# Hybrid decoder block: dilated attention, state-space mixer, gated feed-forward, caches

A Trainium2 kernel in Tile, and a series of changes to it. Each change is traced through the code, then its result is given.

The kernel runs one block over 1032 token columns, 1024 prompt and 8 decode tokens, with features on 128 partitions in eight blocks. Each large product splits both operands into a rounded `F32R` part and a remainder, and `unit` accumulates three matmuls per 128 rows in one PSUM tile. The feed-forward output is summed over four groups of hidden tiles: the first three groups collect in `fac`, and the last adds its product, takes the squares, normalises with `finish` or a closing sum, adds the residual `hres` and stores `yT` in the three column chunks of `CL`. Hidden tiles rotate over twelve `tx` slots and sixteen `act` slots, and `hres` reuses eight of the `tx` slots. Semaphores and slot waits are generated from the tile accesses, while `behind` only fixes an issue order.

## The inputs

The reference program's inputs, by name, type and shape:

~~~text
x_prompt: float32 [1, 1024, 1024]
x_sample: float32 [8, 1, 1024]
cache_kv_w128: float32 [1, 8, 128, 2, 8, 64]
cache_kv_w512: float32 [1, 8, 512, 2, 8, 64]
cache_kv_w2048: float32 [1, 8, 2048, 2, 8, 64]
state_conv: float32 [1, 8, 3, 1536]
state_ssm: float32 [1, 8, 16, 64, 128]
norm_mix_pre: float32 [1, 1024]
norm_mix_post: float32 [1, 1024]
norm_ffn_pre: float32 [1, 1024]
norm_ffn_post: float32 [1, 1024]
w_in: float32 [1, 1024, 7184]
w_out: float32 [1, 1536, 1024]
conv_w: float32 [1, 4, 1536]
conv_b: float32 [1, 1536]
dt_bias: float32 [1, 16]
a_log: float32 [1, 16]
d_skip: float32 [1, 16]
ssd_norm_w: float32 [1, 1024]
w_ffn_in: float32 [1, 1024, 5632]
w_ffn_out: float32 [1, 2816, 1024]
~~~

## The kernel

This version passes the check below. Parts that the changes do not touch are left out, as marked.

~~~python
from contextlib import ExitStack, contextmanager
import numpy as np
import concourse.bass as bass
import concourse.tile as tile
from concourse import mybir
F32 = mybir.dt.float32
F32R = mybir.dt.float32r
AF = mybir.ActivationFunctionType
ALU = mybir.AluOpType
AX = mybir.AxisListType
PSUM = bass.MemoryType.PSUM
DRAM = bass.MemoryType.DRAM
P = 128
D = 1024
S = 1024
NB = 8
T = S + NB
KT = D // P
CW = T // 3
CH = [(i * CW, (i + 1) * CW) for i in range(3)]
CL = [(0, 388), (388, 776), (776, T)]
LW = 388
GAP = ((1, 1, 3), (1, 1, 4), (2, 4, 8))
HID = 2816
HT = HID // P
NG = 3
WIN = (128, 512, 2048)
DIL = (1, 4, 16)
PKW = tuple(min(w, S) for w in WIN)
HP = 4
PAST = 2048
EPS = 1e-6
HB = T // 4
CACHE = ((4, 0), (4, 1), (4, 2), (5, 0), (5, 2), (6, 1), (7, 0), (7, 2))
RATE = (0.35, 0.43)
NEG = -1e30
SCALE = 0.125
PC_NORM = 0
PC_CW = PC_NORM + 5 * 8
PC_CB = PC_CW + 48
PC_DS = PC_CB + 12
PC_N = PC_DS + 8
MIX_PRE, MIX_POST, FFN_PRE, FFN_POST, SSD_NORM = range(5)
def trunk(tc, a, o):
# ... lines 45 to 47 left out
    def prio(kind):
        old, tc.cur_priority = tc.cur_priority, ctr[kind]
        yield
        ctr[kind], tc.cur_priority = tc.cur_priority, old
    es = ExitStack()
    def pool(stack, name, bufs=1, space=None, side=None):
        kw = {}
        if space is not None:
            kw["space"] = space
        if side is not None:
            kw["side"] = side
        return stack.enter_context(tc.tile_pool(name=name, bufs=bufs, **kw))
# ... lines 60 to 71 left out
    def dtile(name, shape):
        return dram.tile(shape, F32, name=name)
    def side_ps(name="sp"):
        return pss.tile([P, 512], F32, tag="sp", name=name)
    def att_ps(name="ap"):
        p = {"sps": psa, "nps": psn}.get(name, pst)
        return p.tile([P, 512], F32, tag="ap", name=name)
# ... lines 79 to 96 left out
    def after(ins, first):
        tc.add_manual_dep(ins.ins, first.ins.name,
                          mybir.DependencyInfo(mybir.DependencyClass.Sync, mybir.DependencyReason.DATA),
                          reason="order")
    def behind(ins, prev):
        tc.add_manual_dep(ins.ins, prev.ins.name,
                          mybir.DependencyInfo(mybir.DependencyClass.NoSync, mybir.DependencyReason.DATA),
                          reason="order")
    def next_copy(ins):
        pace[1] += pace[0]
        if copies and pace[1] >= 1:
            pace[1] -= 1
            d, s = copies.pop()
            after(nc.sync.dma_start(out=d, in_=s), ins)
    ident = const.tile([P, P], F32, name="ident")
    ones = const.tile([P, P], F32, name="ones")
    par = const.tile([P, PC_N], F32, name="par")
    dat = const.tile([P, HP * NB], F32, name="dat")
    epst = const.tile([P, 1], F32, name="epst")
    def nw(which, k):
        c = PC_NORM + which * 8 + k
        return par[:, c:c + 1]
    nload = [0]
    def load_w(src, cols, share=False, kind="w"):
        with prio(kind):
            wr = wrp.tile([P, 1024], F32, tag="wr", name="wr")
            wh = whp.tile([P, 1024], F32R, tag="wh", name="wh")
            wl = wlp.tile([P, 1024], F32R, tag="wl", name="wl")
            nc.sync.dma_start(out=wr[:, :cols], in_=src)
            nload[0] += 1
            if nload[0] == 1:
                for q in range(4):
                    qs = slice(q * 256, (q + 1) * 256)
                    nc.gpsimd.tensor_scalar(out=wh[:, qs], in0=wr[:, qs], scalar1=1.0, scalar2=0.0, op0=ALU.mult,
                                            op1=ALU.add)
                    nc.gpsimd.tensor_tensor(out=wl[:, qs], in0=wr[:, qs], in1=wh[:, qs], op=ALU.subtract)
            elif share == 2:
                nc.scalar.copy(wh[:, :cols], wr[:, :cols])
                nc.gpsimd.tensor_tensor(out=wl[:, :cols], in0=wr[:, :cols], in1=wh[:, :cols], op=ALU.subtract)
            elif share and nload[0] % 2:
                nc.scalar.copy(wh[:, :cols], wr[:, :cols])
                nc.vector.tensor_tensor(out=wl[:, :cols], in0=wr[:, :cols], in1=wh[:, :cols], op=ALU.subtract)
            else:
                nc.scalar.copy(wh[:, :cols], wr[:, :cols])
                nc.vector.tensor_tensor(out=wl[:, :cols], in0=wr[:, :cols], in1=wh[:, :cols], op=ALU.subtract)
        return wh, wl
    def unit(ps, w, hs, ls, c, ch=CH):
        wh, wl = w
        c0, c1 = ch[c]
        n = len(hs)
        with prio("main"):
            for k in range(n):
                ws = slice(k * P, (k + 1) * P)
                for j, (x, y) in enumerate(((wh, hs[k]), (wl, hs[k]), (wh, ls[k]))):
                    last = nc.tensor.matmul(ps, x[:, ws], y[:, c0:c1], start=(k == 0 and j == 0),
                                            stop=(k == n - 1 and j == 2))
        return last
    gpools = [psg]
    ngp = [0]
    def gps(name="g", cw=CW):
        q = gpools[ngp[0] % len(gpools)]
        ngp[0] += 1
        if q is psg:
            return q.tile([P, 512], F32, tag="g", name=name)[:, :cw]
        return q.tile([P, 512], F32, tag="sp" if q is pss else "ap", name=name)[:, :cw]
    def gemm(src, cols, hs, ls, evac, cc=(0, 1, 2), share=False, ends=None):
        w = load_w(src, cols, share)
        for c in cc:
            ps = gps()
            last = unit(ps, w, hs, ls, c)
            if ends:
                ends[0][ends[1], c] = last
            with prio("evac"):
                next_copy(evac(c, ps))
        return last
    def rms(src_ps, dst):
        nc.scalar.activation(out=dst, in_=src_ps, func=AF.Sqrt, bias=epst, scale=1.0 / D)
        nc.vector.reciprocal(dst, dst)
# ... lines 175 to 181 left out
    xh = [actp.tile([P, T], F32R, tag="act", name=f"xh{k}") for k in range(KT)]
    xl = [actp.tile([P, T], F32R, tag="act", name=f"xl{k}") for k in range(KT)]
    with ExitStack() as ps0:
        xp = pool(ps0, "xp", 3, side="left")
        sp = pool(ps0, "sqp", 3, side="left")
        for c, (c0, c1) in enumerate(CH):
            xc = xp.tile([P, KT, CW], F32, tag="xc", name="xc")
            with prio("evac"):
                ssq = side_ps("ssq")
                for k in range(KT):
                    nc.sync.dma_start(out=xc[:, k], in_=a["xT"][k, :, c0:c1])
                    sq = sp.tile([P, CW], F32, tag="sq", name="sq")
                    nc.scalar.activation(out=sq, in_=xc[:, k], func=AF.Square)
                    nc.tensor.matmul(ssq[:, :CW], ones, sq, start=(k == 0), stop=(k == KT - 1))
                r = sp.tile([P, CW], F32, tag="r", name="r")
# ... lines 197 to 206 left out
    def scaled(dst, ps, c, r):
        c0, c1 = CH[c]
        return nc.vector.tensor_tensor(out=dst, in0=ps, in1=r[:dst.shape[0], c0:c1], op=ALU.mult)
# ... lines 210 to 233 left out
    cos = rc.tile([P, T], F32, name="cos")
    sin = rc.tile([P, T], F32, name="sin")
    mask = ac.tile([P, 2 * P], F32, name="mask")
    mask2 = ac.tile([P, P], F32, name="mask2")
    dec = [const.tile([P, NG, HP, NB], F32, name=f"dec{i}") for i in range(3)]
    mx = ac.tile([P, NG, 8, 8], F32, name="mx")
    ngm = ac.tile([P, NG, 8, 8], F32, name="ngm")
    den = ac.tile([P, NG, 8, 8], F32, name="den")
# ... lines 242 to 251 left out
    tri = sc.tile([P, P], F32, name="tri")
    dtb = sc.tile([P, 144], F32, name="dtb")
    alog = sc.tile([P, 144], F32, name="alog")
    wdt = rawp.tile([P, KT, 16], F32, tag="raw", name="wdt")
    wdth = sc.tile([P, KT, 32], F32R, name="wdth")
    cst = sc.tile([P, 12, NB, 3], F32, name="cst")
    xd = sc.tile([P, 12, NB], F32, name="xd")
    cd_ = sc.tile([P, 12, NB], F32, name="cdc")
    ct_ = sc.tile([P, 12, NB], F32, name="ctc")
    pcv = sc.tile([P, 12, 3], F32, name="pcv")
# ... lines 262 to 267 left out
    def cw(m, j):
        c = PC_CW + m * 4 + j
        return par[:, c:c + 1]
    for m in range(12):
        xb = swpp.tile([P, 3 + T], F32, tag="swp", name="xb")
        with prio("evac"):
            nc.gpsimd.memset(xb[:, 0:3], 0.0)
        def ev(c, ps, xb=xb):
            c0, c1 = CH[c]
            return nc.scalar.copy(xb[:, 3 + c0:3 + c1], ps)
# ... lines 278 to 290 left out
        with prio("side"):
            cv = rawp.tile([P, T], F32, tag="raw", name="cv")
# ... lines 293 to 307 left out
        def bc8(x):
            return x.unsqueeze(2).to_broadcast([P, 12, NB])
# ... lines 310 to 321 left out
    dtT = rawp.tile([32, T], F32, tag="raw", name="dtT")
# ... lines 323 to 336 left out
    def small(name, n=144):
        return sc.tile([P, n], F32, name=name)
    with prio("side"):
# ... lines 340 to 373 left out
        cst_sb = csp.tile([16, 8, P], F32, tag="e", name="cst_sb")
# ... lines 375 to 383 left out
        for i, src in ((0, dt), (1, s1)):
            dex = csp.tile([NB, 16, 64], F32, tag="e", name="dex")
# ... lines 386 to 390 left out
        ddt = sc.tile([P, 2, KT, NB], F32, name="ddt")
        nc.vector.tensor_copy(ddt.rearrange("p i k b -> p (i k b)"), dtp[:, :P])
        dtx = sc.tile([P, KT, NB], F32, name="dtx")
# ... lines 394 to 396 left out
        bcr = sc.tile([32, P], F32, name="bcr")
        nc.vector.tensor_copy(bcr, btp[:32, :P])
        nc.sync.dma_start(out=bcr_d, in_=bcr)
        yd = sc.tile([P, KT, NB], F32, name="yd")
    def ssm_decode(g, hf):
        bs = slice(hf * 4, hf * 4 + 4)
        bcb = []
        for j in (g, 2 + g):
            t = xgp.tile([P, 4, P], F32, tag="xg", name="bd")
# ... lines 406 to 410 left out
        for k in range(g * 4, g * 4 + 4):
            hs = sdp.tile([P, 4, P], F32, tag="xdt", name="hs")
            tm = sdp.tile([P, 4, P], F32, tag="xdd", name="tm", bufs=1)
# ... lines 414 to 422 left out
    hst = sc.tile([P, 2, 512], F32, name="hst")
    def ssd(c, g):
        ts = slice(c * P, (c + 1) * P)
        hc = slice(c * 16 + g * 8, c * 16 + g * 8 + 8)
        def b64(x):
            return x[:, hc].unsqueeze(2).to_broadcast([P, 8, 64])
        def v64(x):
            return x.rearrange("p (h x) -> p h x", h=8)
        xg = xgp.tile([P, 4, P], F32, tag="xg", name="xg")
        nc.sync.dma_start(out=xg, in_=xs_d[g * 4:g * 4 + 4, :, ts].rearrange("q p t -> p q t"))
        bg = xgp.tile([P, 2, P], F32, tag="bg", name="bg")
        nc.sync.dma_start(out=bg, in_=bc_d.rearrange("(i g) p t -> g p i t", g=2)[g][:, :, ts])
        e = csp.tile([P, 8, P], F32, tag="e", name="e")
# ... lines 436 to 441 left out
        xdt = sdp.tile([P, 512], F32, tag="xdt", name="xdt")
        xdd = sdp.tile([P, 512], F32, tag="xdd", name="xdd", bufs=1)
# ... lines 444 to 448 left out
        gm = sdp.tile([P, P], F32, tag="gm", name="gm")
        bt = sdp.tile([P, P], F32, tag="bt", name="bt")
        nc.vector.tensor_tensor(out=gm, in0=gb[:, 0:P], in1=tri, op=ALU.mult)
        nc.scalar.copy(bt, gb[:, P:2 * P])
        if c:
            eb = sdp.tile([P, 4, P], F32, tag="eb", name="eb")
# ... lines 455 to 487 left out
    with prio("side"):
# ... lines 489 to 494 left out
        t8 = sc.tile([P, KT, NB], F32, name="t8")
# ... lines 496 to 500 left out
    def perm(x, g, j):
        if g == 0:
            return x[:, j * P:(j + 1) * P]
        if g == 1:
            r, m = j // 2, j % 2
            return x[:, 0:S].rearrange("p (i r) -> p r i", r=4)[:, r, m * P:(m + 1) * P]
        return x[:, j * P:(j + 1) * P]
    def porder(x, g):
        d = DIL[g]
        if d == 1:
            return x[:, 0:S]
        return x[:, 0:S].rearrange("p (i r) -> p r i", r=d)
    def pview(x, g):
        d = DIL[g]
        if d == 1:
            return x[:, 0:S]
        return x[:, 0:S].rearrange("p (r i) -> p r i", r=d)
    def proj_raw(mt):
        rw = rawp.tile([P, T], F32, tag="raw", name="rw")
        def ev(c, ps, rw=rw):
            c0, c1 = CH[c]
            return nc.scalar.copy(rw[:, c0:c1], ps)
        gemm(a["w_in"][mt], 1024, xh, xl, ev)
        return rw
    def do_v(g, hp):
        rw = proj_raw(g * 12 + 8 + hp)
        with prio("side"):
            nc.sync.dma_start(out=o[f"pv{g}"][hp], in_=rw[:, S - PKW[g]:S])
            nc.vector.tensor_copy(dec[2][:, g, hp], rw[:, S:T])
            vt = vtp.tile([P, 8, P], F32, tag="vt", name="vt")
            if g == 2:
                vp = swpp.tile([P, 3 + T], F32, tag="swp", name="vp")
# ... lines 533 to 541 left out
    def do_qk(g, hp, which):
        rw = proj_raw(g * 12 + 4 * which + hp)
        with prio("side"):
            sw = swpp.tile([P, 3 + T], F32, tag="swp", name="sw")
# ... lines 546 to 551 left out
            qr = qp.tile([P, S], F32, tag="qr", name="qr")
# ... lines 553 to 561 left out
    def attend(g, hp, qr, kr, vt):
        nh = nhp.tile([P, S], F32, tag="nh", name="nh")
        for j in range(8):
# ... lines 565 to 579 left out
            sm = smp.tile([P, 2, 2 * P], F32, tag="sm", name="sm")
# ... lines 581 to 599 left out
            pt = ptp.tile([P, 4, P], F32, tag="pt", name="pt")
# ... lines 601 to 621 left out
    def pattern(g):
# ... lines 623 to 628 left out
        with prio("side"):
            stt = ac.tile([P, 8, 16], F32, name=f"stt{g}")
# ... lines 631 to 648 left out
    with prio("side"):
        bones = dcp.tile([P, 2], F32, name="bones")
# ... lines 651 to 653 left out
        prod = dcp.tile([P, NG, HP * NB], F32, name="prod")
        sal = dcp.tile([32, 2, NG, 129], F32, name="sal")
    def dec_scores(g):
        nc.vector.tensor_tensor(out=prod[:, g], in0=dec[0][:, g].rearrange("p h b -> p (h b)"),
                                in1=dec[1][:, g].rearrange("p h b -> p (h b)"), op=ALU.mult)
        rows = dcp.tile([NB, 3, 512], F32, tag="rows", name="rows")
# ... lines 660 to 666 left out
        scs = dcp.tile([P, 2, HP, NB], F32, tag="scs", name=f"scs{g}")
        for b in range(NB):
            kt = ckp.tile([P, 512], F32, tag="kv", name="kt")
            nc.sync.dma_start(out=kt, in_=a[f"cache{g}"][b].rearrange("(k r) c -> r k c", r=DIL[g])[0, :, 0:512])
            qb = qbp.tile([P, 512], F32, tag="qb", name="qb")
# ... lines 672 to 689 left out
    with prio("side"):
        dec_scores(2)
        dmx = dcp.tile([32, 2], F32, name="dmx")
        dde = dcp.tile([32, 2], F32, name="dde")
# ... lines 694 to 706 left out
        for g in range(NG):
            pn = dcp.tile([32, 2, 64], F32, name=f"pn{g}")
# ... lines 709 to 715 left out
        dpt = const.tile([P, NG, 2, 32], F32, name="dpt")
        nc.vector.tensor_copy(dpt.rearrange("p g h x -> p (g h x)"), pnp[:, P:P + 192])
        dnv = const.tile([P, NG, HP * NB], F32, name="dnv")
# ... lines 719 to 731 left out
    QT = 256
    cvp = pool(rst, "cvp", 6, side="right")
    ah = cap.tile([P, HP, T], F32R, name="ah")
    al = cap.tile([P, HP, T], F32R, name="al")
    with prio("late"):
        sn = []
        for g in range(NG):
            t = cap.tile([P, 8, 16], F32, name=f"sn{g}")
            nc.sync.dma_start(out=t, in_=st_d[g].rearrange("(n i) f -> i n f", i=P))
            sn.append(t)
        mm = cap.tile([P, 8, 8], F32, name="mm")
        md = cap.tile([P, 8, 8], F32, name="md")
        mt_ = cap.tile([P, 8, 8], F32, name="mt_")
# ... lines 745 to 747 left out
        for g in range(NG):
            t = cap.tile([P, 8, 8], F32, name=f"wg{g}")
            nc.vector.tensor_tensor(out=t, in0=sn[g][:, :, 0:8], in1=mm, op=ALU.subtract)
            nc.scalar.activation(out=t, in_=t, func=AF.Exp, scale=SCALE)
            wg.append(t)
            if g == 0:
                nc.vector.tensor_tensor(out=md, in0=t, in1=sn[g][:, :, 8:16], op=ALU.mult)
# ... lines 755 to 758 left out
        wo = cap.tile([P, NG, 8, 8], F32, name="wo")
        wtp = side_ps("wtp")
        for g in range(NG):
            nc.vector.tensor_tensor(out=wo[:, g].rearrange("p h n -> p n h"), in0=wg[g], in1=md, op=ALU.mult)
            nc.tensor.transpose(wtp[:64, g * P:(g + 1) * P], wo[:, g].rearrange("p h n -> p (h n)"), ident)
        wts = cap.tile([64, NG, P], F32, name="wts")
        nc.scalar.copy(wts.rearrange("r g t -> r (g t)"), wtp[:64, :NG * P])
        nc.sync.dma_start(out=w_d.rearrange("g h (n t) -> (h n) g t", t=P), in_=wts)
        for q in range(S // QT):
            for hp in range(HP):
                qs = slice(q * QT, (q + 1) * QT)
                nt = mgp.tile([P, NG, QT], F32, tag="nt", name="nt")
                nc.sync.dma_start(out=nt, in_=n_d[:, hp, :, qs].rearrange("g p t -> p g t"))
                wt = mgp.tile([P, NG, QT], F32, tag="wt", name="wt")
                for h in range(2):
                    nc.sync.dma_start(out=wt[h * 64:(h + 1) * 64],
                                      in_=w_d[:, 2 * hp + h, qs].unsqueeze(0).to_broadcast([64, NG, QT]))
                nc.gpsimd.tensor_tensor(out=nt, in0=nt, in1=wt, op=ALU.mult)
                nc.vector.tensor_tensor(out=nt[:, 0], in0=nt[:, 0], in1=nt[:, 1], op=ALU.add)
# ... lines 778 to 780 left out
    with prio("side"):
        rt = rowp.tile([P, T], F32, tag="row", name="rt")
        acc = gp.tile([P, T], F32, tag="acc", name="acc", bufs=1)
    yg = []
    zlast, zts = {}, []
    for k in range(KT):
        if k == 4:
            gpools[:] = [psg, pss]
        zt = gp.tile([P, T], F32, tag="zt", name="zt")
        def ev(c, ps, zt=zt):
            c0, c1 = CH[c]
            return nc.scalar.copy(zt[:, c0:c1], ps)
        zts.append(zt)
        gemm(a["w_in"][36 + k], 1024, xh, xl, ev, ends=(zlast, k))
        with prio("side"):
            yt = mixp.tile([P, T], F32, tag="mix", name=f"yg{k}")
            nc.sync.dma_start(out=yt, in_=y_d[k])
        with prio("evac"):
            nc.scalar.activation(out=zt, in_=zt, func=AF.Silu)
            nc.vector.tensor_tensor(out=yt, in0=yt, in1=zt, op=ALU.mult)
            yg.append(yt)
            if k == 0:
                nc.scalar.activation(out=acc, in_=yt, func=AF.Square)
            else:
                nc.scalar.activation(out=zt, in_=yt, func=AF.Square)
                if k < KT - 2:
                    nc.gpsimd.tensor_tensor(out=acc, in0=acc, in1=zt, op=ALU.add)
    with prio("late"):
        sel = cap.tile([P, NB * NB], F32, name="sel")
        nc.vector.memset(sel, 0.0)
        nc.vector.memset(sel[:, 0:NB * NB:NB + 1], 1.0)
        ops = att_ps("nps")
        for b in range(NB):
            vts = []
            for g in range(NG):
                vt = cvp.tile([P, 512], F32, tag="cv", name="cvt")
                nc.sync.dma_start(out=vt, in_=a[f"cache{g}"][b].rearrange("(k r) c -> r k c", r=DIL[g])[0, :, 512:1024])
                pw = dpt[:, g].rearrange("p h (x b) -> p b x h", b=NB)[:, b].unsqueeze(3)
                v4 = vt.rearrange("p (x h d) -> p x h d", x=HP, h=2)
                (nc.gpsimd if g else nc.vector).tensor_tensor(out=v4, in0=v4, in1=pw.to_broadcast([P, HP, 2, 64]),
                                                              op=ALU.mult)
                vts.append(vt)
            nc.vector.tensor_tensor(out=vts[0], in0=vts[0], in1=vts[1], op=ALU.add)
            nc.vector.tensor_tensor(out=vts[0], in0=vts[0], in1=vts[2], op=ALU.add)
            behind(nc.tensor.matmul(ops[:NB], sel[:, b * NB:(b + 1) * NB], vts[0], start=(b == 0), stop=(b == NB - 1)),
                   zlast[CACHE[b]])
        osb = cvp.tile([NB, 512], F32, tag="cv", name="osb")
        nc.scalar.copy(osb, ops[:NB])
        otp = att_ps("nps")
        for hp in range(HP):
            nc.tensor.transpose(otp[:, hp * NB:(hp + 1) * NB], osb[:, hp * P:(hp + 1) * P], ident[:NB, :NB])
# ... lines 832 to 840 left out
    with prio("evac"):
        for k in range(KT):
            sh.append(actp.tile([P, T], F32R, tag="act", name=f"sh{k}"))
            sl.append(actp.tile([P, T], F32R, tag="act", name=f"sl{k}"))
        for cs_ in (slice(0, 2 * CW), slice(2 * CW, T)):
            for k in range(KT):
                hi, lo = sh[k][:, cs_], sl[k][:, cs_]
                nc.scalar.activation(out=hi, in_=yg[k][:, cs_], func=AF.Copy, scale=nw(SSD_NORM, k))
                nc.vector.scalar_tensor_tensor(out=lo, in0=yg[k][:, cs_], scalar=nw(SSD_NORM, k), in1=hi,
                                               op0=ALU.mult, op1=ALU.subtract)
    gpools.append(psa)
    ngp[0] = 0
    mix = [mixp.tile([P, T], F32, tag="mix", name=f"mix{m}") for m in range(KT)]
    def ssm_ev(m):
        return lambda c, ps: scaled(mix[m][:, CH[c][0]:CH[c][1]], ps, c, rt)
    def ssm_w(m, share=False):
        return load_w(a["w_out"][m][:, 512:1536], 1024, share)
    ws = [ssm_w(m) for m in range(2)]
    pq = [[gps() for c in range(2)] for m in range(2)]
    with prio("main"):
        for k in range(KT):
            for m in range(2):
                for j in range(3):
                    for c in range(2):
                        ins = nc.tensor.matmul(pq[m][c], ws[m][j == 1][:, k * P:(k + 1) * P],
                                         (sl if j == 2 else sh)[k][:, CH[c][0]:CH[c][1]],
                                         start=(k == 0 and j == 0), stop=(k == KT - 1 and j == 2))
                        if (k, m, j, c) == (3, 1, 2, 1):
                            middle = ins
    with prio("evac"):
        for c, (c0, c1) in enumerate(CH):
            sp_ = att_ps("ptp")
            behind(nc.tensor.matmul(sp_[:, :CW], ones, acc[:, c0:c1], start=True, stop=False), middle)
            for i in (KT - 2, KT - 1):
                nc.tensor.matmul(sp_[:, :CW], ones, zts[i][:, c0:c1], start=False, stop=(i == KT - 1))
            rms(sp_[:, :CW], rt[:, c0:c1])
    gst.close()
    np_ = pool(mst, "np", 2, side="left")
    with prio("evac"):
        for m in range(2):
# ... lines 881 to 887 left out
    def load_pair(m, keep):
        with prio("w"):
            if keep:
                wh = (rowp.tile([P, T], F32R, tag="row", name=f"wah{m}")[:, :1024] if m
                      else wrs.tile([P, 1024], F32R, name=f"wah{m}"))
                wl = wrs.tile([P, 1024], F32R, name=f"wal{m}")
            else:
                wh = whp.tile([P, 1024], F32R, tag="wh", name="wh")
                wl = wlp.tile([P, 1024], F32R, tag="wl", name="wl")
            wr = wrp.tile([P, 1024], F32, tag="wr", name="wr")
# ... lines 898 to 903 left out
    fh = [actp.tile([P, T], F32R, tag="act", name=f"fh{k}") for k in range(KT)]
    fl = [actp.tile([P, T], F32R, tag="act", name=f"fl{k}") for k in range(KT)]
    silu = []
    def stat(x, first, acc, prev=None):
        if first:
            ins = nc.scalar.activation(out=acc, in_=x, func=AF.Square)
            if prev is not None:
                behind(ins, prev)
        else:
            sq = np_.tile([P, T], F32, tag="fs", name="sq", bufs=2)[:, :CW]
            nc.scalar.activation(out=sq, in_=x, func=AF.Square)
            nc.vector.tensor_tensor(out=acc, in0=acc, in1=sq, op=ALU.add)
    def finish(acc, dst, cw=CW, prev=None):
        sp_ = side_ps("nps")
        ins = nc.tensor.matmul(sp_[:, :cw], ones, acc, start=True, stop=True)
        if prev is not None:
            behind(ins, prev)
        rms(sp_[:, :cw], dst)
    class Norms:
        def __init__(self, c):
            self.c0, self.c1 = CH[c]
            self.acc = np_.tile([P, CW], F32, tag="nacc", name="nacc")
        def part(self, m, ps):
            mv = mix[m][:, self.c0:self.c1]
            r = nc.vector.tensor_tensor(out=mv, in0=mv, in1=ps, op=ALU.add)
            stat(mv, m == 0, self.acc)
            return r
        def first(self, prev):
            c0, c1 = self.c0, self.c1
            with prio("evac"):
                r = np_.tile([P, CW], F32, tag="nr", name="nr", bufs=1)
                finish(self.acc, r, prev=prev)
                self.r = r
        def resid(self, prev):
            c0, c1 = self.c0, self.c1
            with prio("evac"):
                r = self.r
                self.acc = np_.tile([P, CW], F32, tag="nacc", name="nacc2")
                self.h = []
                for i in range(3):
                    n = min(3, KT - 3 * i)
                    x = np_.tile([P, 3, CW], F32, tag="xr", name="xr", bufs=3)
                    nc.sync.dma_start(out=x[:, :n], in_=a["xT"][3 * i:3 * i + n, :, c0:c1].rearrange("k p t -> p k t"))
                    self.h += [x[:, j] for j in range(n)]
                    for m in range(3 * i, 3 * i + n):
                        mv, h = mix[m][:, c0:c1], self.h[m]
                        nc.vector.tensor_tensor(out=mv, in0=mv, in1=r, op=ALU.mult)
                        nc.vector.scalar_tensor_tensor(out=h, in0=mv, scalar=nw(MIX_POST, m), in1=h, op0=ALU.mult,
                                                       op1=ALU.add)
                        stat(h, m == 0, self.acc, silu[-1] if silu and m == 0 else None)
                    nc.sync.dma_start(out=h_d[3 * i:3 * i + n, :, c0:c1].rearrange("k p t -> p k t"), in_=x[:, :n])
        def second(self, prev):
            c0, c1 = self.c0, self.c1
            with prio("evac"):
                r = np_.tile([P, CW], F32, tag="nr", name="nr2", bufs=1)
                finish(self.acc, r, prev=prev)
                for m in range(KT):
                    mv = mix[m][:, c0:c1]
                    nc.vector.scalar_tensor_tensor(out=mv, in0=self.h[m], scalar=nw(FFN_PRE, m), in1=r, op0=ALU.mult,
                                                   op1=ALU.mult)
                    nc.scalar.copy(fh[m][:, c0:c1], mv)
                    self.end = nc.vector.tensor_tensor(out=fl[m][:, c0:c1], in0=mv, in1=fh[m][:, c0:c1], op=ALU.subtract)
    ahead = []
    def step(last, n=1):
        ahead[:] = [(k - n, f) for k, f in ahead]
        while ahead and ahead[0][0] <= 0:
            ahead.pop(0)[1](last)
    def att_part(c):
        nm = Norms(c)
        for m in range(KT):
            if m % 2 == 0:
                pair = kept[m] if m in kept else load_pair(m, False)
            ps = gps()
            last = unit(ps, [x[:, (m % 2) * 512:(m % 2 + 1) * 512] for x in pair], ahs, als, c)
            with prio("evac"):
                nm.part(m, ps)
            step(last, .5)
        ahead.extend(zip(GAP[c], (nm.first, nm.resid, nm.second)))
        return nm
# ... lines 983 to 988 left out
    fst = ExitStack()
    tx = pool(fst, "tx", 12, side="right")
    def far_weights(q):
        with prio("w"):
            wr = wrp.tile([P, 1024], F32, tag="wr", name="wr")
            wh = tx.tile([P, T], F32R, tag="tx", name="wxh")[:, :1024]
            wl = tx.tile([P, T], F32R, tag="tx", name="wxl")[:, :1024]
            nc.sync.dma_start(out=wr, in_=a["w_fin"][q])
            nc.scalar.copy(wh, wr)
            nc.vector.tensor_tensor(out=wl, in0=wr, in1=wh, op=ALU.subtract)
        return wh, wl
    def plain(t, c, w):
        c0, c1 = CH[c]
        pg = gps("pg")
        unit(pg, w[0], fh, fl, c)
        pu = gps("pu")
        last = unit(pu, w[1], fh, fl, c)
        with prio("evac"):
            s = np_.tile([P, T], F32, tag="fs", name="fs", bufs=2)[:, :CW]
            silu.append(nc.scalar.activation(out=s, in_=pg, func=AF.Silu))
            next_copy(nc.vector.tensor_tensor(out=s, in0=s, in1=pu, op=ALU.mult))
            nc.sync.dma_start(out=hid_d[t][:, c0:c1], in_=s)
        step(last, 2)
    half = {}
    def x_raw(s):
        a0 = 2 * s * HB
        A, B = slice(a0, a0 + HB), slice(a0 + HB, a0 + 2 * HB)
        half[s, "b11"] = [(fh[k][:, A], fl[k][:, A]) for k in range(4)]
        half[s, "b21"] = [(fh[4 + k][:, A], fl[4 + k][:, A]) for k in range(4)]
        half[s, "b22"] = [(fh[4 + k][:, B], fl[4 + k][:, B]) for k in range(4)]
    def x_sums(s):
        a0 = 2 * s * HB
        A, B = slice(a0, a0 + HB), slice(a0 + HB, a0 + 2 * HB)
        def split(name, ks, cols):
            hi = tx.tile([P, T], F32R, tag="tx", name=f"x{name}h").rearrange("p (k t) -> p k t", k=4)
            lo = tx.tile([P, T], F32R, tag="tx", name=f"x{name}l").rearrange("p (k t) -> p k t", k=4)
            for k in range(4):
                x = mix[ks + k][:, cols]
                nc.scalar.copy(hi[:, k], x)
                nc.vector.tensor_tensor(out=lo[:, k], in0=x, in1=hi[:, k], op=ALU.subtract)
            half[s, name] = [(hi[:, k], lo[:, k]) for k in range(4)]
# ... lines 1030 to 1039 left out
    def x_last(s):
        a0 = 2 * s * HB
        A, B = slice(a0, a0 + HB), slice(a0 + HB, a0 + 2 * HB)
        with prio("evac"):
            for k in range(4):
                nc.scalar.copy(fh[k][:, B], mix[k][:, A])
                nc.vector.tensor_tensor(out=fl[k][:, B], in0=mix[k][:, A], in1=fh[k][:, B], op=ALU.subtract)
        half[s, "t1"] = [(fh[k][:, B], fl[k][:, B]) for k in range(4)]
# ... lines 1048 to 1051 left out
    def w_blocks(t):
        res = {}
        with prio("w"):
            g = wrp.tile([P, 1024], F32, tag="wr", name="wg")
            nc.sync.dma_start(out=g, in_=a["w_fin"][t])
            u = wrp.tile([P, 1024], F32, tag="wr", name="wu")
            nc.sync.dma_start(out=u, in_=a["w_fin"][HT + t])
            sa = rowp.tile([P, T], F32, tag="row", name="sa")
            sb = rowp.tile([P, T], F32, tag="row", name="sb")
            a11, a12, a21, a22 = g[:, :512], g[:, 512:], u[:, :512], u[:, 512:]
            s1, s2, s3, s4 = sa[:, :512], sa[:, 512:1024], sb[:, :512], sb[:, 512:1024]
            def slot():
                p, tag = wslots[nws[0] % len(wslots)]
                nws[0] += 1
                return p.tile([P, 1024 if p in (whp, wlp) else T], F32R, tag=tag, name="wsl")
            def split(n0, n1, x):
                wh, wl = slot(), slot()
                nc.scalar.copy(wh[:, :1024], x)
                nc.vector.tensor_tensor(out=wl[:, :1024], in0=x, in1=wh[:, :1024], op=ALU.subtract)
                res[n0] = (wh[:, :512], wl[:, :512])
                res[n1] = (wh[:, 512:1024], wl[:, 512:1024])
            def sub(dst, x, y):
                nc.vector.tensor_tensor(out=dst, in0=x, in1=y, op=ALU.subtract)
# ... lines 1075 to 1083 left out
            nc.vector.tensor_tensor(out=w[:, 512:1024], in0=a22, in1=w[:, :512], op=ALU.subtract)
            res["t4"] = (w[:, :512], w[:, 512:1024])
        return res
    def blocks(t, s, w):
        def prod(name):
            q, tag = banks[nbk[0] % 8]
            nbk[0] += 1
            ps = q.tile([P, 512], F32, tag=tag, name="fb")[:, :HB]
            wh, wl = w[name]
            with prio("main"):
                for k, (hi, lo) in enumerate(half[s, name]):
                    ks = slice(k * P, (k + 1) * P)
                    for j, (x, y) in enumerate(((wh, hi), (wl, hi), (wh, lo))):
                        nc.tensor.matmul(ps, x[:, ks], y, start=(k == 0 and j == 0), stop=(k == 3 and j == 2))
            return ps
        def add(dst, x, y):
            return nc.vector.tensor_tensor(out=dst, in0=x, in1=y, op=ALU.add)
        p = np_.tile([P, 4, HB], F32, tag="xr", name="fp", bufs=3)
        o_ = np_.tile([P, 4, HB], F32, tag="fs", name="fo", bufs=2)
# ... lines 1103 to 1124 left out
        with prio("evac"):
            next_copy(add(up[:, 0], u3, b))
            nc.scalar.activation(out=gate, in_=gate, func=AF.Silu)
            nc.vector.tensor_tensor(out=up, in0=up, in1=gate, op=ALU.mult)
            nc.sync.dma_start(out=hid_d[t][:, 2 * s * HB:(2 * s + 2) * HB], in_=up.rearrange("p i t -> p (i t)"))
    groups = [(0, 6), (6, 12), (12, 18), (18, 22)]
    hid = {}
    hslots = [(tx, "tx")] * 12 + [(actp, "act")] * 16
    nhs = [0]
    def hid_load(t):
        with prio("w"):
            hr = (rowp.tile([P, T], F32, tag="row", name="hr") if t < 2
                  else np_.tile([P, T], F32, tag="xr", name="hr", bufs=3))
            nc.sync.dma_start(out=hr, in_=hid_d[t])
            res = []
            for i in range(2):
                p, tag = hslots[nhs[0] % 28]
                nhs[0] += 1
                res.append(p.tile([P, T], F32R, tag=tag, name=f"h{'hl'[i]}{t}"))
            nc.scalar.copy(res[0], hr)
            nc.vector.tensor_tensor(out=res[1], in0=hr, in1=res[0], op=ALU.subtract)
        hid[t] = res
    def ffn_out(gi):
        t0, t1 = groups[gi]
# ... lines 1149 to 1151 left out
        if gi < len(groups) - 1:
            for m in range(KT):
                def ev(c, ps, m=m):
                    c0, c1 = CH[c]
                    if gi == 0:
                        return nc.scalar.copy(fac[m][:, c0:c1], ps)
                    return nc.vector.tensor_tensor(out=fac[m][:, c0:c1], in0=fac[m][:, c0:c1], in1=ps, op=ALU.add)
                gemm(a["w_fout"][m][:, t0 * P:t1 * P], n, hs, ls, ev)
            return
        res = []
        for m in range(KT):
            with prio("w"):
                if m % 2 == 0:
                    wr = wrp.tile([P, 1024], F32, tag="wr", name="wr")
                    nc.sync.dma_start(out=wr.rearrange("p (m x) -> p m x", m=2),
                                      in_=a["w_fout"][m:m + 2, :, t0 * P:t1 * P].rearrange("m p x -> p m x"))
                wt = actp.tile([P, T], F32R, tag="act", name=f"ow{m}")
                wh, wl, src = wt[:, 0:n], wt[:, n:2 * n], wr[:, m % 2 * n:(m % 2 + 1) * n]
                nc.scalar.copy(wh, src)
                nc.gpsimd.tensor_tensor(out=wl, in0=src, in1=wh, op=ALU.subtract)
            res.append((wh, wl))
        hres = []
        with prio("side"):
            for m in range(KT):
                h = tx.tile([P, T], F32, tag="tx", name=f"hres{m}")
                nc.sync.dma_start(out=h, in_=h_d[m])
                hres.append(h)
        acct = np_.tile([P, T], F32, tag="xr", name="facc", bufs=3)
        accs = [acct[:, c0:c1] for c0, c1 in CL]
        def np2(i):
            return actp.tile([P, T], F32, tag="act", name=f"two{i}")[:, 0:2 * n2].rearrange("p (i t) -> p i t", i=2)
        summed = [None]
        sums = []
        n2 = CL[2][1] - CL[2][0]
        two = [np2(i) for i in range(4)]
        hsq = []
        def ev(m, c, ps):
            c0, c1 = CL[c]
            fv, acc = fac[m][:, c0:c1], accs[c][:, :c1 - c0]
            if c == 2:
                fv = two[m // 2][:, m % 2]
            r = nc.vector.tensor_tensor(out=fv, in0=fac[m][:, c0:c1], in1=ps, op=ALU.add)
            if c == 2 and m >= KT // 2:
                if not hsq:
                    hsq.append(np_.tile([P, T], F32, tag="fs", name="hsq", bufs=2))
                sq = hsq[0][:, m % 4 * n2:(m % 4 + 1) * n2]
                nc.scalar.activation(out=sq, in_=fv, func=AF.Square)
                sums.append(sq)
            elif m == 0:
                nc.scalar.activation(out=acc, in_=fv, func=AF.Square)
            else:
                sq = np_.tile([P, T], F32, tag="fs", name="fsq", bufs=2)
                nc.scalar.activation(out=sq[:, :c1 - c0], in_=fv, func=AF.Square)
                summed[0] = nc.vector.tensor_tensor(out=acc, in0=acc, in1=sq[:, :c1 - c0], op=ALU.add)
            nc.scalar.activation(out=fv, in_=fv, func=AF.Copy, scale=nw(FFN_POST, m))
            return r
        def out_unit(m, c, w):
            ps = gps(cw=CL[c][1] - CL[c][0])
            last = unit(ps, w, hs, ls, c, CL)
            with prio("evac"):
                next_copy(ev(m, c, ps))
            return last
        def put(c, m, r, prev=None):
            c0, c1 = CL[c]
            fv = fac[m][:, c0:c1]
            ins = nc.vector.tensor_tensor(out=fv, in0=fv, in1=r, op=ALU.mult)
            if prev is not None:
                behind(ins, prev)
            nc.vector.tensor_tensor(out=fv, in0=fv, in1=hres[m][:, c0:c1], op=ALU.add)
            nc.sync.dma_start(out=o["yT"][m, :, c0:c1], in_=fv)
        def put2(i, r):
            c0, c1 = CL[2]
            t = two[i]
            nc.vector.tensor_tensor(out=t, in0=t, in1=r.unsqueeze(1).to_broadcast([P, 2, n2]), op=ALU.mult)
            for j in range(2):
                nc.vector.tensor_tensor(out=t[:, j], in0=t[:, j], in1=hres[2 * i + j][:, c0:c1], op=ALU.add)
            nc.sync.dma_start(out=o["yT"][2 * i:2 * i + 2, :, c0:c1].rearrange("k p t -> p k t"), in_=t)
        r = None
        lasts = {}
        for c, (c0, c1) in enumerate(CL):
            for m in range(KT):
                last = lasts[m] = out_unit(m, c, res[m])
                if c and m == 1:
                    with prio("evac"):
                        p0, p1 = CL[c - 1]
                        r = rowp.tile([P, T], F32, tag="row", name="fr")[:, :p1 - p0]
                        finish(accs[c - 1][:, :p1 - p0], r, p1 - p0, prev=last)
                if c and m > 1:
                    with prio("evac"):
                        for i in ((m - 2,) if m < KT - 1 else (m - 2, m - 1, m)):
                            put(c - 1, i, r, summed[0])
        with prio("evac"):
            r = rowp.tile([P, T], F32, tag="row", name="fr")[:, :n2]
            sp_ = side_ps("nps")
            parts = [(accs[c][:, :n2], lasts[5]), (sums[0], lasts[6]), (sums[1], lasts[6]), (sums[2], lasts[7]),
                     (sums[3], lasts[7])]
            for i, (x, prev) in enumerate(parts):
                behind(nc.tensor.matmul(sp_[:, :n2], ones, x, start=(i == 0), stop=(i == 4)), prev)
            rms(sp_[:, :n2], r)
            for i in range(4):
                put2(i, r)
# ... lines 1253 to 1256 left out
    for t in range(3):
        for c in range(2):
            plain(t, c, pw[t])
    assert not ahead
    for s in range(2):
        x_raw(s)
# ... lines 1263 to 1276 left out
    fac = [mixp.tile([P, T], F32, tag="mix", name=f"fac{m}") for m in range(KT)]
    for gi, (t0, t1) in enumerate(groups):
        for t in range(t0, t1):
            hid_load(t)
# ... lines 1281 to 1304 left out
def laid_out(inp):
# ... lines 1306 to 1315 left out
    cols = [f[n][0].reshape(KT, P).T for n in
            ("norm_mix_pre", "norm_mix_post", "norm_ffn_pre", "norm_ffn_post", "ssd_norm_w")]
    cols.append(f["conv_w"][0].reshape(4, 12, P).transpose(2, 1, 0).reshape(P, 48))
    cols.append(f["conv_b"][0].reshape(12, P).T)
    cols.append(np.repeat(f["d_skip"][0], 64).reshape(KT, P).T)
    r["par"] = np.concatenate(cols, axis=1)
    r["dtb"] = np.broadcast_to(np.tile(f["dt_bias"][0], 9)[None], (P, 144))
    r["alog"] = np.broadcast_to(np.tile(f["a_log"][0], 9)[None], (P, 144))
# ... lines 1324 to 1329 left out
OUTS = {"yT": (KT, P, T), "pconv": (P, 12, 3), "sconv": (P, 12, NB, 3), "pssm": (P, 1024), "sssm": (NB, 1024, P)}
# ... lines 1331 to 1334 left out
def outputs(r):
    y = r["yT"].reshape(D, T).T
    res = [np.ascontiguousarray(y[:S]).reshape(1, S, D), np.ascontiguousarray(y[S:]).reshape(NB, 1, D)]
    for g in range(NG):
        w = PKW[g]
# ... lines 1340 to 1343 left out
        kv = np.stack([k.T.reshape(w, 8, 64), v.T.reshape(w, 8, 64)], axis=1)
        res.append(np.ascontiguousarray(kv)[None, None])
    res.append(np.ascontiguousarray(r["pconv"].transpose(2, 1, 0)).reshape(1, 1, 3, 1536))
    res.append(np.ascontiguousarray(r["pssm"].T).reshape(1, 1, 16, 64, P))
    for g in range(NG):
        res.append(r[f"skv{g}"].reshape(1, NB, WIN[g], 2, 8, 64))
    res.append(np.ascontiguousarray(r["sconv"].transpose(2, 3, 1, 0)).reshape(1, NB, 3, 1536))
    res.append(r["sssm"].reshape(1, NB, 16, 64, P))
    return tuple(res)
def kernel(**inputs):
    import concourse.bacc as _bacc
    from concourse.bass_utils import run_bass_kernel_spmd as _run
    arrays = laid_out(inputs)
    nc = _bacc.Bacc("TRN2", target_bir_lowering=False, num_devices=1)
    a = {k: nc.dram_tensor(f"in_{k}", v.shape, F32, kind="ExternalInput").ap() for k, v in arrays.items()}
    o = {k: nc.dram_tensor(f"out_{k}", s, F32, kind="ExternalOutput").ap() for k, s in OUTS.items()}
    with tile.TileContext(nc, schedule_with_timeline_sim=True) as tc:
        trunk(tc, a, o)
    r = _run(nc, [{f"in_{k}": v for k, v in arrays.items()}], core_ids=[0])
    return outputs({k: r.results[0][f"out_{k}"] for k in OUTS})
~~~

## The check

Each version is built for the chip and then run in the instruction-level simulator with its race detector on. The run must end, and the outputs must be finite and agree with the reference within bounds. A version can fail by a data race (a PSUM bank conflict among them), a semaphore race, a deadlock, NaN or inf, wrong values, a read of memory that it has not written, or a refusal by the build. The simulator fills memory that was never written with NaN and refuses most reads of bytes that still belong to an earlier tile. Tile gives a tile its slot at its first write; tiles of one tag take their slots in the order in which the code first writes them, while other ready work may be reordered; a deadlock over slots is found when the kernel is built.

## Change 1, to the kernel above

~~~diff
--- before.py
+++ after.py
@@ -1179,25 +1179,17 @@
         acct = np_.tile([P, T], F32, tag="xr", name="facc", bufs=3)
         accs = [acct[:, c0:c1] for c0, c1 in CL]
         def np2(i):
-            return actp.tile([P, T], F32, tag="act", name=f"two{i}")[:, 0:2 * n2].rearrange("p (i t) -> p i t", i=2)
+            return tx.tile([P, T], F32, tag="tx", name=f"two{i}")[:, 0:2 * n2].rearrange("p (i t) -> p i t", i=2)
         summed = [None]
         sums = []
         n2 = CL[2][1] - CL[2][0]
         two = [np2(i) for i in range(4)]
-        hsq = []
+        hsq = tx.tile([P, T], F32, tag="tx", name="hsq")
         def ev(m, c, ps):
             c0, c1 = CL[c]
             fv, acc = fac[m][:, c0:c1], accs[c][:, :c1 - c0]
-            if c == 2:
-                fv = two[m // 2][:, m % 2]
-            r = nc.vector.tensor_tensor(out=fv, in0=fac[m][:, c0:c1], in1=ps, op=ALU.add)
-            if c == 2 and m >= KT // 2:
-                if not hsq:
-                    hsq.append(np_.tile([P, T], F32, tag="fs", name="hsq", bufs=2))
-                sq = hsq[0][:, m % 4 * n2:(m % 4 + 1) * n2]
-                nc.scalar.activation(out=sq, in_=fv, func=AF.Square)
-                sums.append(sq)
-            elif m == 0:
+            r = nc.vector.tensor_tensor(out=fv, in0=fv, in1=ps, op=ALU.add)
+            if m == 0:
                 nc.scalar.activation(out=acc, in_=fv, func=AF.Square)
             else:
                 sq = np_.tile([P, T], F32, tag="fs", name="fsq", bufs=2)
@@ -1241,15 +1233,10 @@
                         for i in ((m - 2,) if m < KT - 1 else (m - 2, m - 1, m)):
                             put(c - 1, i, r, summed[0])
         with prio("evac"):
-            r = rowp.tile([P, T], F32, tag="row", name="fr")[:, :n2]
-            sp_ = side_ps("nps")
-            parts = [(accs[c][:, :n2], lasts[5]), (sums[0], lasts[6]), (sums[1], lasts[6]), (sums[2], lasts[7]),
-                     (sums[3], lasts[7])]
-            for i, (x, prev) in enumerate(parts):
-                behind(nc.tensor.matmul(sp_[:, :n2], ones, x, start=(i == 0), stop=(i == 4)), prev)
-            rms(sp_[:, :n2], r)
-            for i in range(4):
-                put2(i, r)
+            r = rowp.tile([P, T], F32, tag="row", name="fr")[:, :c1 - c0]
+            finish(accs[c][:, :c1 - c0], r, c1 - c0)
+            for m in range(KT):
+                put(c, m, r)
     pace[0] = RATE[1]
     gpools.extend((pst, psn))
     pw = [(load_w(a["w_fin"][0], 1024), load_w(a["w_fin"][HT], 1024))]
~~~

The change computes the last column chunk in `fac` with all squares summed into `accs`, ends it with `finish` and `put`, and allocates `two` and `hsq` from `tx` without using them. Two things are to be checked: whether `two` and `hsq` leave the `tx` slots free for `hres` and `hid`, and whether `accs[2]` and `fac` hold all eight blocks' squares and scaled sums when `finish` and `put` read them.

`two = [np2(i) for i in range(4)]` and `hsq = tx.tile(...)` only make tiles, and `np2` slices and rearranges. In the new `ev`, `fv` is `fac[m][:, c0:c1]` for every chunk, and squares go to `acc` or to `sq` of tag "fs". `put2` still names `two`, but nothing calls it. A tile gets its slot at its first write, and these five have none, so they take 0 of 12 slots. The last group holds t = 18 and 19 in `tx`, four tiles, and eight `hres` follow in the slots of t = 14 to 17: 4 + 8 = 12.

For c = 2, m = 0 writes its square to `accs[2]`, and m = 1 to 7 each add a `sq`, which makes eight blocks of 128 rows, the 1024 that `scale=1.0 / D` divides by. `out=fv, in0=fv, in1=ps` adds the last group's product in `fac`, the square reads it, and the `AF.Copy` scales it in place. `finish` and `put` follow in the code on the same tiles, so generated waits order them. Both reads find complete data.

Verdict: it passes the check.

Result: the version passed the check.

## Change 2, to the kernel above

~~~diff
--- before.py
+++ after.py
@@ -1179,12 +1179,12 @@
         acct = np_.tile([P, T], F32, tag="xr", name="facc", bufs=3)
         accs = [acct[:, c0:c1] for c0, c1 in CL]
         def np2(i):
-            return actp.tile([P, T], F32, tag="act", name=f"two{i}")[:, 0:2 * n2].rearrange("p (i t) -> p i t", i=2)
+            return tx.tile([P, T], F32, tag="tx", name=f"two{i}")[:, 0:2 * n2].rearrange("p (i t) -> p i t", i=2)
         summed = [None]
         sums = []
         n2 = CL[2][1] - CL[2][0]
         two = [np2(i) for i in range(4)]
-        hsq = []
+        hsq = tx.tile([P, T], F32, tag="tx", name="hsq")
         def ev(m, c, ps):
             c0, c1 = CL[c]
             fv, acc = fac[m][:, c0:c1], accs[c][:, :c1 - c0]
@@ -1192,9 +1192,7 @@
                 fv = two[m // 2][:, m % 2]
             r = nc.vector.tensor_tensor(out=fv, in0=fac[m][:, c0:c1], in1=ps, op=ALU.add)
             if c == 2 and m >= KT // 2:
-                if not hsq:
-                    hsq.append(np_.tile([P, T], F32, tag="fs", name="hsq", bufs=2))
-                sq = hsq[0][:, m % 4 * n2:(m % 4 + 1) * n2]
+                sq = hsq[:, m % 4 * n2:(m % 4 + 1) * n2]
                 nc.scalar.activation(out=sq, in_=fv, func=AF.Square)
                 sums.append(sq)
             elif m == 0:
~~~

The change allocates the four `two` tiles and one `hsq` tile from `tx` instead of `actp` and `np_`, and keeps the last chunk's arithmetic. Two things are to be checked: whether `tx` can give slots to `two` and `hsq` while `hres` and the last `hid` tiles are live, and whether each `sums` slice of `hsq` keeps its squares until the closing matmuls read it.

`hid_load` takes two entries of the 28 in `hslots` per `t`: t = 18 gets entries 8 and 9, t = 19 gets 10 and 11, all `tx`. Eight `hres` tiles are written after them. So 4 + 8 = 12 slots are held when `ev` for m = 0, c = 2 first writes `two[0]`; `two[1]` to `two[3]` and `hsq` queue behind it.

The four `hid` slots return only after the chunk's `unit` for m = 7, while no result of that chunk is drained before `two[0]` is written. Even those four fall one short of five. The fifth must be an `hres`, last read in `put2` by `in1=hres[2 * i + j][:, c0:c1]`. `put2` needs `r`, `r` needs the closing matmuls, and these read `sums` in `hsq` and squares taken from `two`. That is 8 + 4 + 1 = 13 tiles live at once on 12 slots, a closed ring.

The slices of `hsq` start at 0, 256, 512 and 768 and end at 1024 of 1032 columns, disjoint, with no other writer. Their contents would last, but the build never reaches them.

Verdict: it deadlocks.

Result: the version deadlocked.

~~~text
DeadlockException: Deadlock detected!
Tile two0_17894 (needed by I-18231, InstTensorTensor from kernel.py::1193) is waiting for a slot of tag 'tx' of pool 'tx' (bufs=12); all of that tag's slots are held by hh18_17823, hh19_17829, hl18_17824, hl19_17830, hres0_17877, hres1_17879, hres2_17881, hres3_17883, hres4_17885, hres5_17887, hres6_17889, hres7_17891.
Tile g_18301 (needed by I-18302, InstMatmult from kernel.py::151) is waiting for a slot of tag 'ap' of pool 'pst' (bufs=1); all of that tag's slots are held by g_18218.
Tile g_18320 (needed by I-18321, InstMatmult from kernel.py::151) is waiting for a slot of tag 'ap' of pool 'psn' (bufs=1); all of that tag's slots are held by g_18235.
If the tiles on a line above must be live at the same time, raise bufs= for their tag or give some of them another tag.
[cut]
~~~

## Change 3, on top of change 1

~~~diff
--- before.py
+++ after.py
@@ -1209,20 +1209,19 @@
             ins = nc.vector.tensor_tensor(out=fv, in0=fv, in1=r, op=ALU.mult)
             if prev is not None:
                 behind(ins, prev)
-            nc.vector.tensor_tensor(out=fv, in0=fv, in1=hres[m][:, c0:c1], op=ALU.add)
-            nc.sync.dma_start(out=o["yT"][m, :, c0:c1], in_=fv)
-        def put2(i, r):
-            c0, c1 = CL[2]
-            t = two[i]
-            nc.vector.tensor_tensor(out=t, in0=t, in1=r.unsqueeze(1).to_broadcast([P, 2, n2]), op=ALU.mult)
-            for j in range(2):
-                nc.vector.tensor_tensor(out=t[:, j], in0=t[:, j], in1=hres[2 * i + j][:, c0:c1], op=ALU.add)
-            nc.sync.dma_start(out=o["yT"][2 * i:2 * i + 2, :, c0:c1].rearrange("k p t -> p k t"), in_=t)
+            if c < 2:
+                nc.vector.tensor_tensor(out=fv, in0=fv, in1=hres[m][:, c0:c1], op=ALU.add)
+                nc.sync.dma_start(out=o["yT"][m, :, c0:c1], in_=fv)
+                return
+            n = c1 - c0
+            two = fac[m - m % 2][:, 0:2 * n].rearrange("p (i t) -> p i t", i=2)
+            nc.vector.tensor_tensor(out=two[:, m % 2], in0=fv, in1=hres[m][:, c0:c1], op=ALU.add)
+            if m % 2:
+                nc.sync.dma_start(out=o["yT"][m - 1:m + 1, :, c0:c1].rearrange("k p t -> p k t"), in_=two)
         r = None
-        lasts = {}
         for c, (c0, c1) in enumerate(CL):
             for m in range(KT):
-                last = lasts[m] = out_unit(m, c, res[m])
+                last = out_unit(m, c, res[m])
                 if c and m == 1:
                     with prio("evac"):
                         p0, p1 = CL[c - 1]
~~~

The change makes `put` write the last chunk's final sums in pairs into the first columns of the even `fac` tile, send each pair with one DMA, and drops `put2` and `lasts`. Two things are to be checked: whether the earlier chunks' values in `fac[m - m % 2][:, 0:2 * n]` are no longer needed when overwritten, and whether each DMA to `o["yT"]` reads both halves of its pair in output order.

For c = 2, n is 1032 - 776 = 256, so `fac[m - m % 2][:, 0:2 * n]` is columns 0 to 511 of an even tile: chunk 0's 0 to 387 and chunk 1's 388 to 511. Their last readers are the stores `nc.sync.dma_start(out=o["yT"][m, :, c0:c1], in_=fv)`. Chunk 0's eight `put` calls stand in the c = 1 loop and chunk 1's in the c = 2 loop, ending with i = 5, 6, 7 at m = 7. The overwrites come later in the code, and a write after a read of one tile gets a generated wait on that store. Chunk 2's own sums lie in columns 776 to 1031, above 511, so `in0=fv` stays intact.

An even m fills half 0; the odd m after it has m - m % 2 = m - 1 and fills half 1 of the same tile. The DMA is issued only `if m % 2`, reads both halves, and so waits for both adds. Source and `o["yT"][m - 1:m + 1, :, c0:c1]` rearranged are both 128 x 2 x 256, index i being the block. Four DMAs store eight blocks once each.

Verdict: it passes the check.

Result: the version passed the check.

## Change 4, to the kernel above

~~~diff
--- before.py
+++ after.py
@@ -1241,15 +1241,10 @@
                         for i in ((m - 2,) if m < KT - 1 else (m - 2, m - 1, m)):
                             put(c - 1, i, r, summed[0])
         with prio("evac"):
-            r = rowp.tile([P, T], F32, tag="row", name="fr")[:, :n2]
-            sp_ = side_ps("nps")
-            parts = [(accs[c][:, :n2], lasts[5]), (sums[0], lasts[6]), (sums[1], lasts[6]), (sums[2], lasts[7]),
-                     (sums[3], lasts[7])]
-            for i, (x, prev) in enumerate(parts):
-                behind(nc.tensor.matmul(sp_[:, :n2], ones, x, start=(i == 0), stop=(i == 4)), prev)
-            rms(sp_[:, :n2], r)
-            for i in range(4):
-                put2(i, r)
+            r = rowp.tile([P, T], F32, tag="row", name="fr")[:, :c1 - c0]
+            finish(accs[c][:, :c1 - c0], r, c1 - c0)
+            for m in range(KT):
+                put(c, m, r)
     pace[0] = RATE[1]
     gpools.extend((pst, psn))
     pw = [(load_w(a["w_fin"][0], 1024), load_w(a["w_fin"][HT], 1024))]
~~~

The change replaces the closing five-matmul sum and the `put2` calls for the last chunk with one `finish` on `accs[c]` and a `put` for each block. Two things are to be checked: whether `accs[2]` holds the squares of all eight blocks when `finish` reads it, and whether `fac[m][:, c0:c1]` holds the complete scaled result that `put` normalises and stores.

For c = 2, `ev` still branches on `if c == 2 and m >= KT // 2:`. Blocks 0 to 3 put their squares into `accs[2]`: m = 0 writes it, and m = 1, 2, 3 add to it. Blocks 4 to 7 write theirs to slices of `hsq` and append them to `sums`. The new `finish(accs[c][:, :c1 - c0], r, c1 - c0)` reads `accs[2]` alone, and nothing reads `sums`. Four of eight blocks enter a mean that `scale=1.0 / D` still divides by 1024, so `r` comes out too large.

For the same chunk `fv = two[m // 2][:, m % 2]` receives `fac[m][:, c0:c1]` plus `ps`, and the `AF.Copy` with `nw(FFN_POST, m)` scales that tile. `fac[m][:, 776:1032]` keeps the sum of groups 0 to 2, without the last group's product and without the scale. `put` multiplies exactly these columns by `r`, adds `hres` and stores them.

All of this memory was written and every wait ends, so the run completes. Columns 776 to 1031 of `yT` carry both faults: prompt tokens 776 to 1023 and all eight decode tokens are wrong.

Verdict: it gives wrong values.

Result: the version gave wrong values.

~~~text
output 0 (1, 1024, 1024): relative error 4.250e-01 (under 2e-2 is asked for); farthest at (0, 931, 621): 15.449342727661133 for 289.94158935546875
output 1 (8, 1, 1024): relative error 8.674e-01 (under 2e-2 is asked for); farthest at (3, 0, 1006): 40.274749755859375 for -197.3719482421875
output 2 (1, 1, 128, 2, 8, 64): relative error 2.049e-06 (under 2e-2 is asked for); farthest at (0, 0, 62, 0, 6, 5): 14.045891761779785 for 14.045957565307617
output 3 (1, 1, 512, 2, 8, 64): relative error 2.326e-06 (under 2e-2 is asked for); farthest at (0, 0, 254, 1, 3, 17): -13.042244911193848 for -13.042329788208008
output 4 (1, 1, 1024, 2, 8, 64): relative error 2.343e-06 (under 2e-2 is asked for); farthest at (0, 0, 520, 1, 6, 12): -11.772130966186523 for -11.772216796875
[cut]
~~~
